# A change to a kernel

A Trainium2 kernel in raw Bass. Each change is traced through the code before it is run; then its result is given, and at the end why.

## The inputs

From the reference program:

~~~python
D_MODEL = 1024
BATCH = 1
SEQ = 256
DEPTH = 2
DEC_BATCH = 8
DEC_SEQ = 8
PAST_LEN = 2048
PAGE_SIZE = 128
GLA_HEADS = 4
GLA_DK = 64
GLA_DV = 128
GLA_LOWRANK = 16
GLA_GATE_NORMALIZER = 16.0
GLA_CHUNK = 16
GDN_HEADS = 4
GDN_DK = 128
GDN_DV = 128
GDN_CHUNK = 64
CONV_W = 4
GDN_CONV_DIM = GDN_HEADS * (2 * GDN_DK + GDN_DV)
MIX_WIDTH = GLA_HEADS * GLA_DV + GDN_HEADS * GDN_DV
D_FF_DENSE = 2816
N_EXPERTS = 8
TOP_K = 2
D_FF_EXPERT = 3584
N_DENSE = (DEPTH + 1) // 2
N_MOE = DEPTH // 2
EPS = 1e-6
_SIZES = (GLA_HEADS * GLA_DK, GLA_HEADS * GLA_DK, GLA_HEADS * GLA_DV, GLA_LOWRANK, GLA_HEADS * GLA_DV,
          GDN_CONV_DIM, GDN_HEADS, GDN_HEADS, GDN_HEADS * GDN_DV)
PROJ_DIM = int(sum(_SIZES))
SPLIT_IDX = tuple(int(s) for s in np.cumsum(_SIZES)[:-1])
kernel_name = 'hymba_gla_gdn_adaln_decoder_step'
~~~

The reference program's inputs, by name, type and shape:

~~~text
x_prompt: float32 [1, 256, 1024]
x_sample: float32 [8, 8, 1024]
c_prompt: float32 [1, 1024]
c_sample: float32 [8, 1024]
state_gla: float32 [2, 8, 4, 64, 128]
state_gdn: float32 [2, 8, 4, 128, 128]
state_conv: float32 [2, 8, 3, 1536]
w_ada: float32 [2, 1024, 6144]
b_ada: float32 [2, 6144]
norm_mix: float32 [2, 1024]
w_in: float32 [2, 1024, 3608]
w_gla_gate: float32 [2, 16, 256]
b_gla_gate: float32 [2, 256]
gla_norm: float32 [2, 128]
w_conv: float32 [2, 4, 1536]
a_log: float32 [2, 4]
dt_bias: float32 [2, 4]
gdn_norm: float32 [2, 128]
w_out: float32 [2, 1024, 1024]
norm_ffn: float32 [2, 1024]
w_ff_gate: float32 [1, 1024, 2816]
w_ff_up: float32 [1, 1024, 2816]
w_ff_down: float32 [1, 2816, 1024]
w_router: float32 [1, 1024, 8]
w_exp_gate: float32 [1, 8, 1024, 3584]
w_exp_up: float32 [1, 8, 1024, 3584]
w_exp_down: float32 [1, 8, 3584, 1024]
w_ada_final: float32 [1024, 2048]
b_ada_final: float32 [2048]
norm_final: float32 [1024]
~~~

## The kernel

This version passes the check below. Parts that the changes do not touch are left out, as marked.

~~~python
from contextlib import ExitStack
import numpy as np
import concourse.bass as bass
from concourse import mybir
ALU = mybir.AluOpType
ACT = mybir.ActivationFunctionType
AX = mybir.AxisListType
F32 = mybir.dt.float32
F32R = mybir.dt.float32r
BF16 = mybir.dt.bfloat16
I32 = mybir.dt.int32
P = 128
D = 1024
KD = D // P
TP, NSEQ, LSEQ = 256, 8, 8
TS = NSEQ * LSEQ
T = TP + TS
DEPTH = 2
NC_ = 1 + NSEQ
GH, GK, GV = 4, 64, 128
NH, NK = 4, 128
# ... lines 22 to 31 left out
HALF = KD * CH // 2
SLOTS = 8
PARTS = 5
# ... lines 35 to 40 left out
WORK = 14080
# ... lines 42 to 44 left out
TD = KD * T
FAR = 4096.0
TILES = [(0, P), (P, P), (TP, TS)]
LEVELS = [1, 2, 4, 8, 16, 32, 64]
H_ADA, H_IN, H_OUT, H_GU, H_DN = 8, (UNITS + 1) // 2, 2 * N_OUT, FD, 2 * KD
AT_IN = [H_ADA, H_ADA + H_IN + 3 * H_ADA + H_OUT + H_GU + H_DN]
AT_ADA = [0] + [a + H_IN + H_ADA * i for a in AT_IN for i in range(3)]
AT_OUT = [a + H_IN + 3 * H_ADA for a in AT_IN]
# ... lines 53 to 64 left out
MOE = list(moe_slots())
SPREAD = [(GATE, 1), (UP, 0), (UP, 1), (DOWN, 0)]
# ... lines 67 to 75 stand in the diff
    "gla_sstate": 2, "gla_state": 2, "gla_state_in": 32, "gla_tok": 6, "gla_tr": 3, "gla_vm": 4, "gx": 1, "hl_in": KD, "hl_out": KD, "la": 1,
    "out_mm": 8, "proj": 29, "proj_mm": 29, "small_mm": 1, "smallw_in": 16, "x_mix": 8, "xp_ready": 1,
# ... lines 78 to 120 left out
    put(b, CB, "before", np.tile((e[None, :] < e[:, None]).reshape(-1), (P, 1)))
    return f, b
def mid(ap, n):
    return ap.unsqueeze(1).to_broadcast([ap.shape[0], n, ap.shape[1]])
def last(ap, n):
    return ap.unsqueeze(len(ap.shape)).to_broadcast([*ap.shape, n])
def build(nc, A, O):
    ctx = ExitStack()
    with ctx:
        def sb(name, shape, dt=F32):
            return ctx.enter_context(nc.sbuf_tensor(name, shape, dt))
        def sem(name):
            return ctx.enter_context(nc.semaphore(name))
# ... lines 134 to 137 left out
        with ExitStack() as over:
            wscr = over.enter_context(nc.sbuf_tensor("wscr", [P, PARTS * HALF], F32))
# ... lines 140 to 150 left out
        rv8, rs8, rt8 = (sb(n, [P, 2 * NH]) for n in ("rv8", "rs8", "rt8"))
        gAB = sb("gate_ab", [P, 3 * 2 * NH])
        gX, gL, gEB, gG, gBE, gGC, gGL, gD, gEG, gDK, gBG = (
# ... lines 154 to 157 left out
        gEL = sb("g_expend", [P, NH * NSEQ])
# ... lines 159 to 165 left out
        def overlay(*wanted):
            with ExitStack() as over:
                return [over.enter_context(nc.sbuf_tensor(n, [P, size], dt)) for n, size, dt in wanted]
        W, hT_ = overlay(("work", WORK + TD, F32), ("hT", TD, F32))
        _, hh_, hl_ = overlay(("under_h", WORK, F32), ("hh", TD, F32R), ("hl", TD, F32R))
        fah_, fal_ = overlay(("ff_high", FD * T, F32R), ("ff_low", FD * T, F32R))
        hth_, htl_, oneh_, hgh_, hgl_, eath_, eatl_, _ = overlay(
            ("htok_high", 3 * D, F32R), ("htok_low", 3 * D, F32R), ("onehot", 3 * P, F32R), ("hg_high", 2 * D, F32R),
            ("hg_low", 2 * D, F32R), ("act_high", 2 * CH, F32R), ("act_low", 2 * CH, F32R), ("rest", 16, F32))
        _ = sb("region", [P, WORK + 2 * TD])
        hT, hh, hl = (t[:, :].rearrange("p (k t) -> p k t", k=KD) for t in (hT_, hh_, hl_))
        def w(at, n):
            return W[:, at:at + n]
        def v3(ap, a):
            return ap.rearrange("p (a b) -> p a b", a=a)
        def col(name):
            at, n = SM[name]
            return small[:, at:at + n]
        def cst(name, rows=P):
            at, n = CF[name]
            return cf[0:rows, at:at + n]
        def cbf(name, rows=P):
            at, n = CB[name]
            return cb[0:rows, at:at + n]
        ident, ones = cst("ident"), cst("ones")
        TL = 4 * T
        QK, V1, G1, ZT = w(0, TL), w(TL, TL), w(2 * TL, TL), w(3 * TL, TL)
        CV = w(4 * TL, 3 * TL)
        R = 7 * TL
        qk3, v13, g13, zt3, cv3 = v3(QK, 4), v3(V1, 4), v3(G1, 4), v3(ZT, 4), v3(CV, CT)
        LA = v3(w(R, 2 * T), 2)
        R1 = R + 2 * T
# ... lines 198 to 228 left out
        DS = w(R, NH * NSEQ * NK).rearrange("p (h s v) -> p h s v", h=NH, s=NSEQ)
        assert R + NH * NSEQ * NK <= WORK - 1024
# ... lines 231 to 241 stand in the diff
        ABANK = B[1]
        PBANK = (B[0], B[1], B[2], B[7])
# ... lines 244 to 262 left out
        def S(name):
            if name not in sems:
                sems[name] = sem(name)
            return sems[name]
        def after(eng, name, l, v):
            eng.wait_ge(S(name), PER_LAYER[name] * l + v)
# ... lines 269 to 303 left out
        def split_high(ac, n):
# ... lines 305 to 307 left out
            ac.activation(whi[:, part(n), 0:width(n)], raw[:, n % SLOTS, 0:width(n)], ACT.Copy).then_inc(S("w_high"), 1)
        def split_low(ve, n):
            ve.wait_ge(S("w_high"), NTH[n] + 1)
            ve.tensor_tensor(wlo[:, n % SLOTS, 0:width(n)], raw[:, n % SLOTS, 0:width(n)], whi[:, part(n), 0:width(n)],
                             ALU.subtract).then_inc(S("w_low"), 1)
        def width(n):
            return FD * P // 2 if AT_DN <= n < AT_DN + H_DN else HALF
        def parts(n):
# ... lines 316 to 327 stand in the diff
            def to(self, n):
                while self.next < len(SPLITS) and SPLITS[self.next] <= n:
                    self.one(self.eng, SPLITS[self.next])
                    self.next += 1
# ... lines 332 to 338 left out
        def again_high(ac, x, j):
            ac.wait_ge(*again_landed(x, j))
            ac.wait_ge(*again(x, j - R_PARTS))
            ac.activation(whi[:, j % R_PARTS, :], raw[:, j % R_SLOTS, :], ACT.Copy).then_inc(S("w_high"), 1)
# ... lines 343 to 351 left out
            def go(self, ins, name=None):
                name = name or self.name
                self.n[name] = self.n.get(name, 0) + 1
                ins.then_inc(S(name), 1)
            def do(self, ins, name=None):
                self.go(ins, name)
                self.eng.wait_ge(S(name or self.name), self.n[name or self.name])
# ... lines 359 to 362 left out
        def _(sp):
# ... lines 364 to 405 left out
        def _(po):
# ... lines 407 to 441 left out
        def _(pe):
            def mm(out, lhsT, rhs, start=True, stop=True, **k):
                return pe.matmul(out, lhsT, rhs, start=start, stop=stop, **k)
# ... lines 445 to 449 left out
            def heads_sum(tag, sq):
                pe.wait_ge(S(f"sq_{tag[0]}"), tag[1])
                q = v3(sq, 4)
                for h in range(4):
                    ins = mm(XB[0][32 * h:32 * h + 32, 0:T], ones[:, 0:32], q[:, h, :])
                ins.then_inc(S(f"ss_{tag[0]}"), 1)
            def heads_spread(tag):
                pe.wait_ge(S(f"rs_{tag[0]}"), tag[1])
                for h, f, t, bank, at in SPREAD_AT:
                    ins = mm(XB[bank][:, at:at + t - f], ident[:, 32 * h:32 * h + 1].to_broadcast([P, P]), rs[:, f:t])
                ins.then_inc(S(f"rsb_{tag[0]}"), 1)
# ... lines 461 to 479 left out
            def ada_turn(x):
                pe.wait_ge(S("ada_rows"), x + 1)
                for j in range(4):
                    ins = pe.transpose(ABANK[:, j * P:(j + 1) * P], AROW[:, j * P:(j + 1) * P], ident)
                ins.then_inc(S("ada_turned"), 1)
            ada(0, 0, 1, 2, 3)
            for l in range(DEPTH):
# ... lines 487 to 566 left out
                def gla_sample_values(p):
# ... lines 568 to 581 left out
                def gla_sample_state(h):
# ... lines 583 to 586 left out
                    for c, bank in enumerate((XB[2], XB[0])):
                        rows = slice(32 * c, 32 * c + 32)
                        ins = mm(bank[lo:lo + 64, :], GKDT[rows, p * P + lo:p * P + lo + 64], GVM[rows, :, :])
# ... lines 590 to 598 stand in the diff
                        ins.then_inc(S("dtr"), 1)
                    tri = cst("tri") if i < 2 else cst("tri_s", TS)
                    for h in range(NH):
                        ins = mm(NB[3][:, h * nt:(h + 1) * nt],
# ... lines 603 to 609 stand in the diff
                            ins = pe.transpose(NB[b][:, h * nt:(h + 1) * nt], src[0:nt, h * P:(h + 1) * P], ident[0:nt, 0:nt])
                        ins.then_inc(S("dtb"), 1)
                def products(i):
                    t0, nt = TILES[i]
                    after(pe, "dqkT", l, 2 * i + 2)
                    for bank, r0 in ((NB[1], 4), (NB[0], 0)):
                        for h in range(NH):
# ... lines 617 to 663 stand in the diff
                        after(pe, "gdn_state_in", l, 16)
                    for h in range(NH):
                        o = NB[1][0:nt, h * P:(h + 1) * P]
                        if i < 2:
                            ins = mm(o, DU[0:nt, h * nt:(h + 1) * nt], DVB[0:nt, h * P:(h + 1) * P], True, i == 0)
# ... lines 669 to 676 stand in the diff
                            ins = mm(o, DU[0:nt, h * nt:(h + 1) * nt], DVB[0:nt, h * P:(h + 1) * P], False, True,
                                     skip_group_check=True)
                            if h < NH - 1:
                                ins.then_inc(S("dvn_part"), 1)
                    ins.then_inc(S("dvn_mm"), 1)
                def state_part(DKD, DY):
                    for h in range(NH):
# ... lines 684 to 690 stand in the diff
                        state_part(DKD, DY)
                    for h in range(NH):
# ... lines 693 to 696 left out
                        if i == 2:
                            ins = mm(o, DY[:, h * P:(h + 1) * P], ident[:, TS:], False, True)
# ... lines 699 to 712 stand in the diff
                ada(x, 1)
# ... lines 714 to 718 left out
                products(0)
# ... lines 720 to 761 stand in the diff
                        after(pe, "gdn_sstate", l, h - 1)
# ... lines 763 to 769 stand in the diff
                    if j % 2 == 0:
# ... lines 771 to 835 left out
            for i in range(3):
                for j in range(i + 1):
                    rows = TILES[j][1]
# ... lines 839 to 841 left out
            for j in range(3):
                rows = TILES[j][1]
# ... lines 844 to 890 left out
            def beside(e, c, kind, b):
# ... lines 892 to 991 left out
        def _(ac):
            own = Own(ac, "act_own")
            def act(out, in_, func, **k):
                return ac.activation(out, in_, func, **k)
            def rsqrt_seed(tag, x=None, y=None):
                x = rv[:, :] if x is None else x
                y = rs[:, :] if y is None else y
                act(warm[:, :], warm[:, :], ACT.Abs_reciprocal_sqrt, bias=1.0)
                ac.wait_ge(S(f"var_{tag[0]}"), tag[1])
                act(y, x, ACT.Abs_reciprocal_sqrt).then_inc(S(f"rs0_{tag[0]}"), 1)
# ... lines 1002 to 1004 left out
            high = Split(ac, split_high)
            def ada_rows(x):
                ac.wait_ge(S("ada_mm"), 2 * x + 2)
                act(AROW, ABANK[:, :], ACT.Copy).then_inc(S("ada_rows"), 1)
# ... lines 1009 to 1028 left out
            for l in range(DEPTH):
# ... lines 1030 to 1038 left out
                act(LRT, B[0][0:AR, 0:T], ACT.Copy).then_inc(S("proj"), 1)
# ... lines 1040 to 1050 left out
                for u in range(UNITS - 1):
                    bank = PBANK[(u + 1) % 4]
                    after(ac, "proj_mm", l, u + 2)
                    if u < CT:
# ... lines 1055 to 1060 left out
                        act(XS[:, u % 4, :, CW - 1:], v3(bank[:, TP:T], NSEQ), ACT.Copy).then_inc(S("proj"), 1)
                    else:
                        act(dest[u], bank[:, 0:T], ACT.Silu if u >= 20 else ACT.Copy).then_inc(S("proj"), 1)
# ... lines 1064 to 1068 left out
                    if u == 3:
# ... lines 1070 to 1074 left out
                        act(v3(gEB[:, :], 3), v3(gAB[:, :], 3)[:, :, NH:2 * NH], ACT.Exp, scale=-1.0).then_inc(S("gact"), 1)
# ... lines 1076 to 1087 left out
                def gla_tokens(i):
                    nt = TILES[i][1]
                    after(ac, "gla_tr", l, i + 1)
                    act(GVT[0:nt, :], XB[0][0:nt, :], ACT.Copy).then_inc(S("gla_tok"), 1)
                    after(ac, "gla_ktr", l, i + 1)
                    act(GKDT[0:nt, :], XB[1][0:nt, 0:256], ACT.Copy).then_inc(S("gla_tok"), 1)
                def gla_result(i):
                    t0, nt = TILES[i]
                    after(ac, "gla_o_mm", l, i + 1)
                    if i < 2:
                        act(hT[:, 0:GH:2, t0:t0 + nt], v3(GOB[0][:, 0:2 * nt], 2), ACT.Copy)
                        act(hT[:, 1:GH:2, t0:t0 + nt], v3(GOB[1][:, 0:2 * nt], 2), ACT.Copy).then_inc(S("gla_o"), 1)
# ... lines 1100 to 1114 stand in the diff
                def turned_back(i):
                    t0, nt = TILES[i]
                    for b in range(2):
# ... lines 1118 to 1146 stand in the diff
                    act(hT[:, GH:, t0:t0 + nt], v3(NB[2][:, 0:4 * nt], 4), ACT.Copy).then_inc(S("do"), 1)
                gla_tokens(0)
# ... lines 1149 to 1157 left out
                gla_result(1)
                masks(1)
# ... lines 1160 to 1189 stand in the diff
                for j in range(KD):
                    if j % 2:
# ... lines 1192 to 1208 left out
            for u in range(6):
# ... lines 1210 to 1212 left out
                act(HTH[0:nt, i, 512 * c:512 * c + 512], B[2 + c][0:nt, :], ACT.Copy).then_inc(S("htok_high"), 1)
# ... lines 1214 to 1226 left out
            def beside(e, c, kind, b):
# ... lines 1228 to 1235 left out
                if c == 5 and (kind, b) == (UP, 0):
                    ac.wait_ge(S("e_wT_mm"), e + 1)
                    act(ONEWT, B[5][:, 0:T], ACT.Copy).then_inc(S("e_wT"), 1)
            for q, (kind, g, b) in enumerate(MOE):
                n = AT_MOE + q
                e, c = g // NCH, g % NCH
                if kind == GATE and b:
                    if g:
                        ac.wait_ge(S("e_tr"), g)
                        act(EATH[:, (g - 1) % 2, :], B[4][:, :], ACT.Copy).then_inc(S("e_turn_high"), 1)
# ... lines 1246 to 1287 left out
        def _(ve):
            own = Own(ve, "vec_own")
            do, go = own.do, own.go
            tt, ts, stt, cp = ve.tensor_tensor, ve.tensor_scalar, ve.scalar_tensor_tensor, ve.tensor_copy
# ... lines 1292 to 1296 left out
            def norm(t, shift, scale, ahead=None, phase=None, name=None):
                A_, B_ = md(scale), md(shift)
                hs, xs = (v[:, :, TP:].rearrange("p k (s u) -> p k s u", s=NSEQ) for v in (hT, xT))
# ... lines 1300 to 1331 left out
            def heads_square(tag, o, sq):
                do(tt(v3(sq, 4), o, o, ALU.mult), f"sq_{tag[0]}")
            def heads_root(tag):
                ve.wait_ge(S(f"ss_{tag[0]}"), tag[1])
                do(ts(rv[:, :], XB[0][:, 0:T], 1.0 / GV, EPS, ALU.mult, ALU.add), f"var_{tag[0]}")
                refine(tag, rs[:, :], rv[:, :], rt[:, :])
                go(cp(rt[:, 0:1], rs[:, 0:1]), f"rs_{tag[0]}")
            def heads_gate(o, gate, weight):
                do(stt(o, v3(gate, 4), weight, o, ALU.mult, ALU.mult))
            def heads_scale(tag, o, done, each):
                ve.wait_ge(S(f"rsb_{tag[0]}"), tag[1])
                for n, (h, f, t, bank, at) in enumerate(SPREAD_AT):
                    go(tt(o[:, h, f:t], o[:, h, f:t], XB[bank][:, at:at + t - f], ALU.mult),
                       done if n == 4 or each and n < 3 else None)
# ... lines 1346 to 1357 left out
            def ada_add(x):
                ve.wait_ge(S("ada_turned"), x + 1)
                turned = ABANK[:, :].rearrange("p (j g n) -> p j g n", j=4, g=4)[:, :, :, 0:NC_]
                do(tt(mod[:, 16 * x:16 * x + 16, :].rearrange("p (g j) n -> p j g n", g=4), turned,
                      last(bada[:, 16 * x:16 * x + 16].rearrange("p (g j) -> p j g", g=4), NC_), ALU.add), "ada_done")
                for name, at in (("nm0", 8), ("nf0", 32), ("nm1", 56), ("nf1", 80), ("nfin", 104)):
                    if 16 * x <= at < 16 * x + 16:
                        do(stt(md(at), md(at), 1.0, last(col(name), NC_), ALU.add, ALU.mult))
            ve.wait_ge(S("x_in"), 16)
            for l in range(DEPTH):
# ... lines 1368 to 1459 left out
                def gla_scored(i):
# ... lines 1461 to 1487 left out
                def spread(h):
                    if h == 0:
                        after(ve, "gla_tok", l, 6)
                    else:
                        after(ve, "gla_ss_mm", l, h)
                    do(tt(GVM[0:TS, :, :], mid(GVT[0:TS, h * P:(h + 1) * P], 4), last(cst("seq4", TS), GV), ALU.mult), "gla_vm")
                def decayed(p):
                    after(ve, "gla_o_mm", l, 3)
                    do(tt(GSS[p], GSS[p], last(v3(gEB_[:, :], 2)[:, p, :], GV), ALU.mult))
# ... lines 1497 to 1505 left out
                low.to(AT_IN[l] + 12)
# ... lines 1507 to 1526 stand in the diff
                    dx, dy = v3(DX[0:nt, 0:n4], 4), v3(DY[0:nt, 0:n4], 4)
# ... lines 1528 to 1536 left out
                    go(tt(v3(DKB[0:nt, :], 4), kn, last(gBG[0:nt, 4 * i:4 * i + 4], NK), ALU.mult))
# ... lines 1538 to 1544 stand in the diff
                    after(ve, "dkk", l, 2 * i + 1)
                    do(tt(DM[0:nt, 0:n4], NB[1][0:nt, 0:n4], DY[0:nt, 0:n4], ALU.mult))
                    m3 = v3(DM[0:nt, 0:n4], 4)
                    do(tt(m3, m3, last(gBE[0:nt, 4 * i:4 * i + 4], nt), ALU.mult))
# ... lines 1549 to 1582 stand in the diff
                    do(cp(DSP, v3(NB[3][:, :], 4)), "gdn_state")
# ... lines 1584 to 1593 stand in the diff
                    after(ve, "dw", l, 3)
                    w3 = v3(DMB[:, 0:n4], 4)
                    for h in range(NH):
                        if h >= 2:
                            after(ve, "dvn_part", l, h - 1)
                        own_w, own_q = (w(WQ_AT[h % 2] + x, NSEQ * (P + LSEQ)).rearrange("p (s u) -> p s u", s=NSEQ)[:, :, 0:LSEQ]
# ... lines 1600 to 1616 stand in the diff
                gla_carried(0)
# ... lines 1618 to 1621 left out
                normalize(1)
# ... lines 1623 to 1643 stand in the diff
                    vm = v3((D01, D34)[h % 2], 4)
                    go(tt(vm[0:TS, :, :], mid(DY[0:TS, h * P:(h + 1) * P], 4), last(cst("seq4", TS), NK), ALU.mult), "dvm")
                    do(tt(DS[:, h, :, :], DS[:, h, :, :], last(v3(gEL[:, :], 4)[:, h, :], NK), ALU.mult))
                def sample_state(h):
                    after(ve, "dss_mm", l, h + 1)
                    for c in range(2):
                        d = DS[:, h, 4 * c:4 * c + 4, :]
                        go(tt(d, d, v3(SBANK[h % 2][c][:, :], 4), ALU.add), "gdn_sstate" if c else None)
                o2, tag2 = hT[:, GH:, :], ("heads", 2 * l + 2)
                heads_square(tag2, o2, w(4 * TL, TL))
                low_parts(3 * l + 1, "hl_out", range(GH))
                heads_root(tag2)
                heads_gate(o2, ZT, col(f"gdnn{l}"))
                ada_add(x + 2)
                heads_scale(tag2, o2, "gdn_fin", True)
# ... lines 1659 to 1712 left out
            for u in range(6):
# ... lines 1714 to 1716 left out
                tt(HTL[0:nt, i, f], B[2 + c][0:nt, :], HTH[0:nt, i, f], ALU.subtract).then_inc(S("htok"), 1)
# ... lines 1718 to 1753 left out
            def beside(e, c, kind, b):
# ... lines 1755 to 1900 left out
~~~

## The check

Each version is built for the chip and then run in the instruction-level simulator with its race detector on. The run must end, and the outputs must be finite and agree with the reference within bounds. A version can fail by a data race, a semaphore race, a deadlock, NaN or inf, wrong values, a read of memory that it has not written, or a refusal by the build. The simulator fills memory that was never written with NaN and refuses most reads of bytes that still belong to an earlier tile.

## Change 1, to the kernel above

~~~diff
--- before.py
+++ after.py
@@ -67,9 +67,9 @@
 R_SLOTS, R_PARTS = 7, 3
 PER_LAYER = {
     "conv_done": 1, "conv_in": 16, "conv_out": 16, "cv_e": 12, "cv_raw": 12, "dat": 3, "dkk": 6, "dlog": 3,
-    "dmask": 3, "dmb": 34, "do": 3, "do_mm": 3, "dqd": 3, "dqk": 6, "dqkT": 6, "drow": 3, "drowe": 3, "ds_mm": 2,
-    "dsq": 6, "dss_mm": 4, "dtb": 6, "dtr": 9, "dtu": 34, "dtu_mm": 28, "dvm": 4, "dvn": 3, "dvn_mm": 3,
-    "dvn_part": 3, "dw": 3, "dw_mm": 3, "dwm": 4, "dy": 28, "dy_mm": 34, "g": 1, "gact": 1, "gam_mm": 1, "gamc": 1,
+    "dmask": 3, "dmb": 31, "do": 3, "do_mm": 3, "dqd": 3, "dqk": 6, "dqkT": 6, "drow": 3, "drowe": 3, "ds_mm": 2,
+    "dsq": 6, "dss_mm": 4, "dtb": 6, "dtr": 9, "dtu": 31, "dtu_mm": 26, "dvm": 4, "dvn": 3, "dvn_mm": 3,
+    "dvn_part": 3, "dw": 3, "dw_mm": 3, "dwm": 4, "dy": 26, "dy_mm": 31, "g": 1, "gact": 1, "gam_mm": 1, "gamc": 1,
     "gcols": 1, "gdn_done": 1, "gdn_fin": 4, "gdn_sstate": 4, "gdn_state": 2, "gdn_state_in": 16,
     "gdn_state_out": 32, "gexp": 1, "gla_arg": 3, "gla_at": 3, "gla_at_mm": 3, "gla_exp": 3, "gla_fin": 1,
     "gla_ktr": 3, "gla_o": 3, "gla_o_mm": 3, "gla_ops": 3, "gla_out": 48, "gla_s_mm": 2, "gla_ss_mm": 4,
@@ -231,11 +231,16 @@
         DSP = v3(w(512, NH * NK), NH)
         DSET = [[wscr[:, at + 512 * i:at + 512 * (i + 1)] for i in (0, 1, 2, 3, 4, 5, 7, 6, 8)] for at in (PARTS * HALF - 9 * 512, 0)]
         DTY = [v3(wscr[:, at + 512 * 5:at + 512 * 7], 2) for at in (PARTS * HALF - 9 * 512, 0)]
-        DY = DSET[0][7]
+        AT2, DU2 = R1 + 4736 - 256, DSET[1][8]
+        DT2, DY2, DX2 = w(AT2, 512), w(AT2 + 512, 256), w(R1, 256)
+        DSET.append([wscr[:, 9 * 512:10 * 512], wscr[:, 10 * 512:11 * 512], DSET[0][8], DT2[:, 256:], DU2[:, 256:], DT2, DU2, DY2, DX2])
+        DTY.append(v3(w(AT2, 1024), 2))
+        DVN = [DSET[0][7], DSET[1][7], DSET[0][5]]
+        DY = DVN[2]
         D01, D34 = w(0, 512), w(2 * TL, 512)
         WQ_AT = (WORK, WORK + NSEQ * P)
         NB, XB = (B[0], B[4], B[2], B[3]), (B[5], B[6], B[7])
-        IBANK = (NB[0:2], NB[2:4], NB[0:2])
+        IBANK = (NB[0:2], NB[2:4], XB[1:2])
         SBANK = ((B[3], B[4]), (B[1], B[2]))
         STATE_AT = (0, 1, 3, 4)
         OBANK = [B[5 + j % 2] if j else B[0] for j in range(KD)]
@@ -316,12 +321,20 @@
             return whi[:, part(n), 0:width(n)], wlo[:, n % SLOTS, 0:width(n)]
         def split_in(pe, n):
             pe.wait_ge(S("w_low"), NTH[n] + 1)
-        def levels_of(i):
-            return range(7 if i < 2 else 3)
-        def at_level(i, v, hs):
-            return (4 * v + 2 * i if i < 2 else 28 + 2 * v) + hs + 1
-        def at_update(i, v, hs):
-            return (4 * (v - 1) + 2 * i if i < 2 else 24 + 2 * (v - 1)) + hs + 1
+        def chains(v):
+            yield from ((i, hs, v) for i in range(2) for hs in range(2))
+            if 2 <= v < 2 + LEVELS[2]:
+                yield 2, 0, v - 2
+        def chain(i, hs):
+            nt = TILES[i][1]
+            heads = (2 * hs, 2 * hs + 1) if i < 2 else range(NH)
+            return nt, heads, slice(heads[0] * nt, (heads[-1] + 1) * nt), IBANK[i][hs]
+        LEVELS = (7, 7, 3)
+        STEPS = [x for v in range(7) for x in chains(v)]
+        AT_LEVEL = {x: n + 1 for n, x in enumerate(STEPS)}
+        AT_UPDATE = {x: n + 1 for n, x in enumerate(x for x in STEPS if x[2])}
+        FIRST = [x for x in STEPS if x[2] == 0]
+        AT_MASK = {x: n + 1 for n, x in enumerate(FIRST + [(i, hs, v + 1) for i, hs, v in STEPS if v + 1 < LEVELS[i]])}
         class Split:
             def __init__(self, eng, one):
                 self.eng, self.one, self.next = eng, one, 0
@@ -590,9 +603,9 @@
                     ins.then_inc(S("gla_ss_mm"), 1)
                 def turn(i):
                     t0, nt = TILES[i]
-                    if i == 1:
-                        after(pe, "dat", l, 1)
-                        after(pe, "drowe", l, 1)
+                    if i:
+                        after(pe, "dat", l, i)
+                        after(pe, "drowe", l, i)
                     for b in range(3):
                         for h in range(NH):
                             ins = pe.transpose(NB[b][0:nt, h * P:(h + 1) * P], cv3[:, 4 * b + h, t0:t0 + nt], ident)
@@ -603,7 +616,7 @@
                                  gG[0:nt, 4 * i + h:4 * i + h + 1].to_broadcast([nt, P]), tri)
                     ins.then_inc(S("drow"), 1)
                 def turn_back(i):
-                    nt, DT, DU = TILES[i][1], DSET[i % 2][5], DSET[i % 2][6]
+                    nt, DT, DU = TILES[i][1], DSET[i][5], DSET[i][6]
                     for b, src in enumerate((DT, DU)):
                         after(pe, "dqk", l, 2 * i + b + 1)
                         for h in range(NH):
@@ -617,47 +630,49 @@
                             kt = cv3[:, 4 + h, t0:t0 + nt]
                             ins = mm(bank[0:nt, h * nt:(h + 1) * nt], kt, cv3[:, r0 + h, t0:t0 + nt])
                         ins.then_inc(S("dkk"), 1)
-                def invert(group, beside):
-                    after(pe, "dat", l, group[-1] + 1)
-                    after(pe, "drowe", l, group[-1] + 1)
-                    for v in levels_of(group[0]):
-                        for i in group:
-                            nt = TILES[i][1]
-                            DMB, DT, DU, DY = DSET[i % 2][4:8]
-                            for hs in range(2):
-                                after(pe, "dmb", l, at_level(i, v, hs))
-                                if v:
-                                    after(pe, "dtu", l, at_level(i, v - 1, hs))
-                                for h in (2 * hs, 2 * hs + 1) if v > 1 else ():
-                                    o = (h % 2) * nt
-                                    pe.transpose(IBANK[i][hs][0:nt, o:o + nt], DU[0:nt, h * nt:(h + 1) * nt], ident[0:nt, 0:nt])
-                                for h in (2 * hs, 2 * hs + 1):
-                                    c = slice(h * nt, (h + 1) * nt)
-                                    o = 256 + (h % 2) * nt
-                                    if v:
-                                        ins = mm(IBANK[i][hs][0:nt, o:o + nt], DMB[0:nt, c], DU[0:nt, c])
-                                    else:
-                                        ins = pe.transpose(IBANK[i][hs][0:nt, o:o + nt], DMB[0:nt, c], ident[0:nt, 0:nt])
-                                ins.then_inc(S("dy_mm"), 1)
-                        for i in group if v else ():
-                            nt = TILES[i][1]
-                            DMB, DT, DU, DY = DSET[i % 2][4:8]
-                            for hs in range(2):
-                                after(pe, "dy", l, at_update(i, v, hs))
-                                for h in (2 * hs, 2 * hs + 1):
-                                    c = slice(h * nt, (h + 1) * nt)
-                                    o = (h % 2) * nt
-                                    ins = mm(IBANK[i][hs][0:nt, o:o + nt], DT[0:nt, c], DY[0:nt, c])
-                                ins.then_inc(S("dtu_mm"), 1)
+                def invert(beside):
+                    after(pe, "dat", l, 3)
+                    after(pe, "drowe", l, 3)
+                    for v in range(LEVELS[0]):
+                        for i, hs, x in chains(v):
+                            nt, heads, _, bank = chain(i, hs)
+                            DMB, DU = DSET[i][4], DSET[i][6]
+                            after(pe, "dmb", l, AT_MASK[i, hs, x])
+                            if x:
+                                after(pe, "dtu", l, AT_LEVEL[i, hs, x - 1])
+                            elif i == 2:
+                                after(pe, "gla_o", l, 3)
+                            for h in heads if x > 1 else ():
+                                o = (h - heads[0]) * nt
+                                pe.transpose(bank[0:nt, o:o + nt], DU[0:nt, h * nt:(h + 1) * nt], ident[0:nt, 0:nt])
+                            for h in heads:
+                                c = slice(h * nt, (h + 1) * nt)
+                                o = 256 + (h - heads[0]) * nt
+                                if x:
+                                    ins = mm(bank[0:nt, o:o + nt], DMB[0:nt, c], DU[0:nt, c])
+                                else:
+                                    ins = pe.transpose(bank[0:nt, o:o + nt], DMB[0:nt, c], ident[0:nt, 0:nt])
+                            ins.then_inc(S("dy_mm"), 1)
+                        for i, hs, x in chains(v):
+                            if x == 0:
+                                continue
+                            nt, heads, _, bank = chain(i, hs)
+                            DT, DY = DSET[i][5], DSET[i][7]
+                            after(pe, "dy", l, AT_UPDATE[i, hs, x])
+                            for h in heads:
+                                c = slice(h * nt, (h + 1) * nt)
+                                o = (h - heads[0]) * nt
+                                ins = mm(bank[0:nt, o:o + nt], DT[0:nt, c], DY[0:nt, c])
+                            ins.then_inc(S("dtu_mm"), 1)
                         beside(v)
-                    after(pe, "dtu", l, at_level(group[-1], levels_of(group[-1])[-1], 1))
+                    after(pe, "dtu", l, len(STEPS))
                 def keys(i):
-                    nt, DKB, DU = TILES[i][1], DSET[i % 2][1], DSET[i % 2][6]
+                    nt, DKB, DU = TILES[i][1], DSET[i][1], DSET[i][6]
                     for h in range(NH):
                         ins = mm(NB[0][:, h * nt:(h + 1) * nt], DKB[0:nt, h * P:(h + 1) * P], DU[0:nt, h * nt:(h + 1) * nt])
                     ins.then_inc(S("dw_mm"), 1)
                 def new_values(i):
-                    nt, DVB, DMB, DU = TILES[i][1], DSET[i % 2][0], DSET[i % 2][4], DSET[i % 2][6]
+                    nt, DVB, DMB, DU = TILES[i][1], DSET[i][0], DSET[i][4], DSET[i][6]
                     if i < 2:
                         after(pe, "dw", l, i + 1)
                     else:
@@ -669,8 +684,6 @@
                         if i == 1:
                             ins = mm(o, DMB[:, h * nt:(h + 1) * nt], DSP[:, h, :], False, True)
                         if i == 2:
-                            if h == 0:
-                                ada(x + 2, 4, 5)
                             after(pe, "dwm", l, h + 1)
                             for q in range(NSEQ):
                                 mm(NB[1][:, h * P:(h + 1) * P], w(WQ_AT[h % 2] + q * P, P), DS[:, h, q, :], q == 0, q == NSEQ - 1)
@@ -684,7 +697,7 @@
                         ins = mm(NB[3][:, h * P:(h + 1) * P], DKD[:, h * P:(h + 1) * P], DY[:, h * P:(h + 1) * P])
                     ins.then_inc(S("ds_mm"), 1)
                 def outputs(i):
-                    (t0, nt), DKD, DY = TILES[i], DSET[i % 2][2], DSET[i % 2][7]
+                    (t0, nt), DKD, DY = TILES[i], DSET[i][2], DVN[i]
                     after(pe, "dvn", l, i + 1)
                     after(pe, "dqd", l, i + 1)
                     if i == 0:
@@ -699,14 +712,16 @@
                     ins.then_inc(S("do_mm"), 1)
                     if i == 1:
                         state_part(DKD, DY)
-                def settled(i):
-                    after(pe, "gdn_state", l, i + 1)
-                    after(pe, "do", l, i + 1)
-                def samples_beside(v):
-                    if v in (1, 2):
-                        gla_sample_values(v - 1)
+                def beside(v):
+                    if 0 < v < 5:
+                        gla_sample_state(v - 1)
+                    if v == 1:
+                        ada_turn(x)
                     if v > 2:
-                        gla_sample_state(v - 3)
+                        ada(x + 1, v - 3)
+                    if v == 5:
+                        after(pe, "gla_sstate", l, 2)
+                        heads_sum(("heads", 2 * l + 1), QK)
                 gla_scores(0)
                 ada(x, 0)
                 turn(0)
@@ -720,42 +735,42 @@
                 ada(x, 4)
                 turn(1)
                 gla_values(1)
-                ada(x, 5, 6)
                 turn_back(1)
                 gla_scores(2)
                 products(1)
+                ada(x, 5)
+                turn(2)
+                gla_sample_values(0)
+                gla_sample_values(1)
+                ada(x, 6)
+                turn_back(2)
                 ada(x, 7)
-                invert((0, 1), samples_beside)
-                ada_turn(x)
+                products(2)
+                invert(beside)
                 keys(0)
-                heads_sum(("heads", 2 * l + 1), QK)
+                ada(x + 1, 4)
                 new_values(0)
-                ada(x + 1, 0, 1)
+                keys(1)
+                ada(x + 1, 5)
                 outputs(0)
-                ada(x + 1, 2)
-                settled(0)
-                keys(1)
                 heads_spread(("heads", 2 * l + 1))
+                ada(x + 1, 6)
+                after(pe, "gdn_state", l, 1)
                 new_values(1)
-                ada(x + 1, 3, 4)
+                keys(2)
+                ada(x + 1, 7)
+                after(pe, "do", l, 1)
                 outputs(1)
-                ada(x + 1, 5)
-                settled(1)
-                turn(2)
-                ada(x + 1, 6, 7)
-                turn_back(2)
-                products(2)
+                new_values(2)
                 ada_turn(x + 1)
-                invert((2,), lambda v: None)
+                after(pe, "do", l, 2)
+                outputs(2)
                 ada(x + 2, 0, 1, 2, 3)
-                keys(2)
-                new_values(2)
-                outputs(2)
-                ada(x + 2, 6, 7)
                 after(pe, "do", l, 3)
                 heads_sum(("heads", 2 * l + 2), w(4 * TL, TL))
+                ada(x + 2, 4, 5, 6, 7)
+                heads_spread(("heads", 2 * l + 2))
                 ada_turn(x + 2)
-                heads_spread(("heads", 2 * l + 2))
                 def sample_state(h):
                     after(pe, "dvm", l, h + 1)
                     if h >= 2:
@@ -763,7 +778,7 @@
                     vm = (D01, D34)[h % 2]
                     for c in range(2):
                         rows = slice(32 * c, 32 * c + 32)
-                        ins = mm(SBANK[h % 2][c][:, :], DSET[0][2][rows, h * P:(h + 1) * P], vm[rows, 0:512])
+                        ins = mm(SBANK[h % 2][c][:, :], DSET[2][2][rows, h * P:(h + 1) * P], vm[rows, 0:512])
                     ins.then_inc(S("dss_mm"), 1)
                 for j in range(KD):
                     n = AT_OUT[l] + j // 2
@@ -1100,15 +1115,13 @@
                     else:
                         act(hT[:, 0:GH, t0:t0 + nt], v3(XB[1][:, 0:GH * nt], 4), ACT.Copy).then_inc(S("gla_o"), 1)
                 def squares_qk(i):
-                    nt, DM, DMB = TILES[i][1], DSET[i % 2][3], DSET[i % 2][4]
+                    nt, (DM, DMB) = TILES[i][1], DSET[i][3:5] if i < 2 else DSET[i][5:7]
                     for b, dst in ((0, DM), (1, DMB)):
                         after(ac, "dtr", l, 3 * i + b + 1)
-                        if i == 2 and b == 0:
-                            after(ac, "gdn_state", l, i)
                         act(dst[0:nt, :], NB[b][0:nt, :], ACT.Square).then_inc(S("dsq"), 1)
                     rsqrt_seed(("qk", 3 * l + i + 1), rv8[0:nt, :], rs8[0:nt, :])
                 def masks(i):
-                    nt, DY, DX = TILES[i][1], DSET[i % 2][7], DSET[i % 2][8]
+                    nt, DY, DX = TILES[i][1], DSET[i][7], DSET[i][8]
                     after(ac, "dlog", l, i + 1)
                     own.go(act(DX[0:nt, 0:4 * nt], DX[0:nt, 0:4 * nt], ACT.Exp))
                     act(DY[0:nt, 0:4 * nt], DY[0:nt, 0:4 * nt], ACT.Exp).then_inc(S("dmask"), 1)
@@ -1118,29 +1131,29 @@
                         after(ac, "dtb", l, 2 * i + b + 1)
                         act(cv3[:, 4 * b:4 * b + 4, t0:t0 + nt], v3(NB[b][:, 0:4 * nt], 4), ACT.Copy).then_inc(S("dqkT"), 1)
                 def row_decay(i):
-                    nt, DX = TILES[i][1], DSET[i % 2][8]
+                    nt, DX = TILES[i][1], DSET[i][8]
                     after(ac, "dat", l, i + 1)
                     act(DX[:, 0:4 * nt], NB[3][:, 0:4 * nt], ACT.Exp).then_inc(S("drowe"), 1)
-                def invert(group, beside):
-                    for v in levels_of(group[0]):
-                        for i in group if v else ():
-                            nt, DY = TILES[i][1], DSET[i % 2][7]
-                            for hs in range(2):
-                                after(ac, "dy_mm", l, at_level(i, v, hs))
-                                c = slice(2 * hs * nt, (2 * hs + 2) * nt)
-                                if v > 1:
-                                    ins = act(DTY[i % 2][0:nt, :, c], v3(IBANK[i][hs], 2)[0:nt, :, 0:2 * nt], ACT.Copy)
-                                else:
-                                    ins = act(DY[0:nt, c], IBANK[i][hs][0:nt, 256:256 + 2 * nt], ACT.Copy)
-                                ins.then_inc(S("dy"), 1)
+                def invert(beside):
+                    for v in range(LEVELS[0]):
+                        for i, hs, x in chains(v):
+                            if x == 0:
+                                continue
+                            nt, _, c, bank = chain(i, hs)
+                            after(ac, "dy_mm", l, AT_LEVEL[i, hs, x])
+                            if x > 1:
+                                ins = act(DTY[i][0:nt, :, c], v3(bank, 2)[0:nt, :, 0:256], ACT.Copy)
+                            else:
+                                ins = act(DSET[i][7][0:nt, c], bank[0:nt, 256:512], ACT.Copy)
+                            ins.then_inc(S("dy"), 1)
                         beside(v)
                 def keys(i):
-                    n4, DMB = 4 * TILES[i][1], DSET[i % 2][4]
+                    n4, DMB = 4 * TILES[i][1], DSET[i][4]
                     after(ac, "dw_mm", l, i + 1)
                     act(DMB[:, 0:n4], NB[0][:, 0:n4], ACT.Copy, scale=-1.0).then_inc(S("dw"), 1)
                 def new_values(i):
                     after(ac, "dvn_mm", l, i + 1)
-                    act(DSET[i % 2][7], NB[1][:, :], ACT.Copy).then_inc(S("dvn"), 1)
+                    act(DVN[i], NB[1][:, :], ACT.Copy).then_inc(S("dvn"), 1)
                 def outputs(i):
                     t0, nt = TILES[i]
                     after(ac, "do_mm", l, i + 1)
@@ -1160,30 +1173,30 @@
                 turned_back(1)
                 gla_tokens(2)
                 row_decay(1)
-                ada_rows(x)
-                invert((0, 1), lambda v: gla_result(2) if v == 2 else None)
+                squares_qk(2)
+                gla_result(2)
+                masks(2)
+                turned_back(2)
+                row_decay(2)
+                invert(lambda v: ada_rows(x) if v == 0 else None)
+                rsqrt_seed(("heads", 2 * l + 1))
                 keys(0)
                 new_values(0)
-                rsqrt_seed(("heads", 2 * l + 1))
+                keys(1)
                 outputs(0)
-                keys(1)
                 new_values(1)
+                keys(2)
+                ada_rows(x + 1)
                 outputs(1)
-                squares_qk(2)
-                masks(2)
-                ada_rows(x + 1)
-                turned_back(2)
-                row_decay(2)
-                invert((2,), lambda v: None)
-                keys(2)
+                after(ac, "ds_mm", l, 2)
                 high.to(AT_OUT[l] + 1)
                 new_values(2)
                 outputs(2)
                 after(ac, "gla_fin", l, 1)
                 for k in range(GH):
                     act(hh[:, k, :], hT[:, k, :], ACT.Copy).then_inc(S("hh"), 1)
+                rsqrt_seed(("heads", 2 * l + 2))
                 ada_rows(x + 2)
-                rsqrt_seed(("heads", 2 * l + 2))
                 for h in range(NH):
                     after(ac, "gdn_fin", l, h + 1)
                     act(hh[:, GH + h, :], hT[:, GH + h, :], ACT.Copy).then_inc(S("hh"), 1)
@@ -1507,20 +1520,21 @@
                 operands(0)
                 low.to(AT_OUT[l] - 1)
                 after(ve, "proj", l, UNITS)
-                def masked(i, v, hs):
-                    nt, (DM, DMB) = TILES[i][1], DSET[i % 2][3:5]
+                def masked(i, hs, v):
+                    (nt, heads, c, _), (DM, DMB) = chain(i, hs), DSET[i][3:5]
+                    nh = len(heads)
                     if v:
-                        after(ve, "dy_mm", l, at_level(i, v - 1, hs))
-                    c = slice(2 * hs * nt, (2 * hs + 2) * nt)
+                        after(ve, "dy_mm", l, AT_LEVEL[i, hs, v - 1])
                     lev = v3(cbf("level", nt), 7)
-                    do(tt(v3(DMB[0:nt, c], 2), v3(DM[0:nt, c], 2), mid(lev[:, v, 0:nt], 2), ALU.mult), "dmb")
+                    do(tt(v3(DMB[0:nt, c], nh), v3(DM[0:nt, c], nh), mid(lev[:, v, 0:nt], nh), ALU.mult), "dmb")
                 def normalize(i):
-                    (t0, nt), (DVB, DKB, DKD, DM, DMB, DT, DU, DY, DX) = TILES[i], DSET[i % 2]
+                    (t0, nt), (DVB, DKB, DKD, DM, DMB, DT, DU, DY, DX) = TILES[i], DSET[i]
                     n4 = 4 * nt
                     gc = gGC[0:nt, 4 * i:4 * i + 4]
                     after(ve, "dsq", l, 2 * i + 2)
-                    go(ve.tensor_reduce(rv8[0:nt, 0:4], v3(DM[0:nt, :], 4), AX.X, ALU.add))
-                    do(ve.tensor_reduce(rv8[0:nt, 4:8], v3(DMB[0:nt, :], 4), AX.X, ALU.add))
+                    SQQ, SQK = (DM, DMB) if i < 2 else (DT, DU)
+                    go(ve.tensor_reduce(rv8[0:nt, 0:4], v3(SQQ[0:nt, :], 4), AX.X, ALU.add))
+                    do(ve.tensor_reduce(rv8[0:nt, 4:8], v3(SQK[0:nt, :], 4), AX.X, ALU.add))
                     do(ts(rv8[0:nt, :], rv8[0:nt, :], EPS, None, ALU.add), "var_qk")
                     after(ve, "drow", l, i + 1)
                     nu, nl = (cbf("neg_u"), cbf("neg_l")) if i < 2 else (cbf("neg_us", TS), cbf("neg_ls", TS))
@@ -1538,7 +1552,7 @@
                     after(ve, "dtr", l, 3 * i + 3)
                     go(tt(v3(DVB[0:nt, :], 4), v3(NB[2][0:nt, :], 4), last(gBE[0:nt, 4 * i:4 * i + 4], NK), ALU.mult))
                 def strict(i):
-                    (t0, nt), (DVB, DKB, DKD, DM, DMB, DT, DU, DY, DX) = TILES[i], DSET[i % 2]
+                    (t0, nt), (DVB, DKB, DKD, DM, DMB, DT, DU, DY, DX) = TILES[i], DSET[i]
                     n4 = 4 * nt
                     dx = v3(DX[0:nt, 0:n4], 4)
                     after(ve, "dmask", l, i + 1)
@@ -1549,34 +1563,32 @@
                     after(ve, "dkk", l, 2 * i + 2)
                     do(tt(cv3[0:nt, 8:12, t0:t0 + nt], v3(NB[0][0:nt, 0:n4], 4), dx, ALU.mult), "dat")
                     after(ve, "dtb", l, 2 * i + 2)
-                    for hs in range(2):
-                        masked(i, 0, hs)
-                        c = slice(2 * hs * nt, (2 * hs + 2) * nt)
-                        go(tt(v3(DT[0:nt, c], 2), mid(ident[0:nt, 0:nt], 2), v3(DMB[0:nt, c], 2), ALU.subtract))
+                    for hs in range(2 if i < 2 else 1):
+                        masked(i, hs, 0)
+                        _, heads, c, _ = chain(i, hs)
+                        nh = len(heads)
+                        go(tt(v3(DT[0:nt, c], nh), mid(ident[0:nt, 0:nt], nh), v3(DMB[0:nt, c], nh), ALU.subtract))
                     after(ve, "drowe", l, i + 1)
                     qd = cv3[:, 0:4, t0:t0 + nt]
                     go(tt(qd, qd, v3(DX[:, 0:n4], 4), ALU.mult), "dqd")
-                    if i < 2:
-                        do(cp(gEL[:, 4 * i:4 * i + 4], v3(DX[:, :], 4)[:, :, P - 1]))
-                    else:
+                    if i == 1:
+                        do(cp(gX[:, 0:4], v3(DX[:, :], 4)[:, :, P - 1]))
+                    if i == 2:
                         do(cp(v3(gEL[:, :], 4), v3(DX[:, 0:n4], 4)[:, :, LSEQ - 1:TS:LSEQ]))
-                def invert(group, beside):
-                    nlev = len(levels_of(group[0]))
-                    for v in range(nlev):
-                        for i in group:
-                            nt, (DT, DU) = TILES[i][1], DSET[i % 2][5:7]
-                            for hs in range(2):
-                                b = IBANK[i][hs]
-                                if v + 1 < nlev:
-                                    masked(i, v + 1, hs)
-                                c = slice(2 * hs * nt, (2 * hs + 2) * nt)
-                                if v == 0:
-                                    after(ve, "dy_mm", l, at_level(i, v, hs))
-                                    do(tt(v3(DU[0:nt, c], 2), mid(ident[0:nt, 0:nt], 2),
-                                          v3(b[0:nt, 256:256 + 2 * nt], 2), ALU.subtract), "dtu")
-                                    continue
-                                after(ve, "dtu_mm", l, at_update(i, v, hs))
-                                do(tt(DU[0:nt, c], DU[0:nt, c], b[0:nt, 0:2 * nt], ALU.subtract), "dtu")
+                def invert(beside):
+                    for v in range(LEVELS[0]):
+                        for i, hs, x in chains(v):
+                            (nt, heads, c, bank), DU = chain(i, hs), DSET[i][6]
+                            if x + 1 < LEVELS[i]:
+                                masked(i, hs, x + 1)
+                            if x == 0:
+                                nh = len(heads)
+                                after(ve, "dy_mm", l, AT_LEVEL[i, hs, 0])
+                                do(tt(v3(DU[0:nt, c], nh), mid(ident[0:nt, 0:nt], nh),
+                                      v3(bank[0:nt, 256:512], nh), ALU.subtract), "dtu")
+                                continue
+                            after(ve, "dtu_mm", l, AT_UPDATE[i, hs, x])
+                            do(tt(DU[0:nt, c], DU[0:nt, c], bank[0:nt, 0:256], ALU.subtract), "dtu")
                         beside(v)
                 def first_state():
                     after(ve, "ds_mm", l, 1)
@@ -1584,10 +1596,10 @@
                 def second_state():
                     after(ve, "ds_mm", l, 2)
                     for h in range(NH):
-                        ins = stt(DSP[:, h, :], DSP[:, h, :], gEL[:, 4 + h:5 + h], NB[3][:, h * P:(h + 1) * P], ALU.mult, ALU.add)
+                        ins = stt(DSP[:, h, :], DSP[:, h, :], gX[:, h:h + 1], NB[3][:, h * P:(h + 1) * P], ALU.mult, ALU.add)
                         go(ins) if h < NH - 1 else do(ins, "gdn_state")
                 def sample_rows():
-                    t0, DMB, n4 = TP, DSET[0][4], 4 * TS
+                    t0, DMB, n4 = TP, DSET[2][4], 4 * TS
                     after(ve, "gla_out", l, 48)
                     for h in range(2):
                         do(ve.memset(w(WQ_AT[h], NSEQ * P), 0.0))
@@ -1600,17 +1612,19 @@
                                         for x in (0, TS))
                         go(cp(own_q, v3(cv3[:, h, t0:t0 + TS], NSEQ)))
                         go(cp(own_w, v3(w3[:, h, :], NSEQ)), "dwm")
-                def samples_beside(v):
-                    if v == 0:
-                        gla_scored(2)
-                    if 1 < v < 6:
-                        spread(v - 2)
-                    if v in (3, 4):
-                        decayed(v - 3)
-                    if v == 4:
+                o1, tag1 = hT[:, 0:GH, :], ("heads", 2 * l + 1)
+                def beside(v):
+                    if v < 4:
+                        spread(v)
+                    if v == 1:
+                        ada_add(x)
+                    if v in (2, 3):
+                        decayed(v - 2)
+                    if v == 3:
                         added(0)
-                    if v == 6:
+                    if v == 5:
                         added(1)
+                        heads_square(tag1, o1, QK)
                 arguments(1)
                 gla_scored(0)
                 normalize(0)
@@ -1623,21 +1637,18 @@
                 gla_carried(1)
                 operands(2)
                 strict(1)
-                invert((0, 1), samples_beside)
-                o1, tag1 = hT[:, 0:GH, :], ("heads", 2 * l + 1)
-                after(ve, "gla_o", l, 3)
-                heads_square(tag1, o1, QK)
-                heads_root(tag1)
-                ada_add(x)
-                first_state()
-                heads_gate(o1, G1, col(f"glan{l}"))
-                second_state()
-                heads_scale(tag1, o1, "gla_fin", False)
+                gla_scored(2)
                 normalize(2)
                 strict(2)
+                after(ve, "gla_o", l, 3)
+                invert(beside)
+                heads_root(tag1)
+                heads_gate(o1, G1, col(f"glan{l}"))
+                first_state()
+                heads_scale(tag1, o1, "gla_fin", False)
+                sample_rows()
                 ada_add(x + 1)
-                invert((2,), lambda v: None)
-                sample_rows()
+                second_state()
                 low.to(AT_OUT[l] + 1)
                 after(ve, "do", l, 3)
                 def sample_values(h):
~~~

### Trace

1. The hunks in order.
- `PER_LAYER`: dmb, dtu and dy_mm go 34→31; dtu_mm and dy go 28→26.
- Buffers: a third `DSET` and `DTY`, `DVN`, and `IBANK[2] = XB[1:2]`.
- Helpers: `chains`, `chain`, `STEPS`, `AT_LEVEL`, `AT_UPDATE`, `AT_MASK`.
- PE: `turn` waits dat and drowe for i=1 and 2. `turn_back`, `invert`, `keys`, `new_values` and `outputs` use `DSET[i]`. `settled` goes. The main order moves turn(2), turn_back(2) and products(2) before one joint invert. `sample_state` reads `DSET[2][2]`.
- ScalarE: `squares_qk(2)` writes `DSET[2][5:7]` and loses its gdn_state wait. The masks, decay and invert changes follow, with a new order.
- VectorE: `masked`, `normalize`, `strict` (gX for chunk 1, gEL for samples), `invert`, `second_state`, `sample_rows`, `beside`, new order.

2. Counts. For v=0 and 1, `chains` gives 4 chains each; for v=2,3,4 it gives 5; for v=5,6 it gives 4. The sum is 31, so dy_mm and dtu at 31 agree. Steps with level 0 number 5, leaving 26 for dy and dtu_mm. Masks are 5 first ones plus 26 later ones, 31. The first masks are issued by strict(0), strict(1), strict(2) in the order (0,0),(0,1),(1,0),(1,1),(2,0), which is `FIRST`. The later ones follow `STEPS`. Counts close.

3. Places of the new set. T=320, TL=1280, R=8960, R1=9600, so AT2 = 9600+4480 = 14080 = WORK. `DT2` is W[14080:14592], `DY2` is 14592 to 14848, and `DTY[2]` spans to 15104, inside WORK+TD = 16640. `DTY[2][:, :, 0:256]` touches DT2[0:256] and DY2 only, so DM2 at DT2[256:] survives. In wscr, DSET[1] ends at 4608, and new slots 9 and 10 take 4608 to 5632. HALF depends on CH, which is left out; if PARTS*HALF is 10240, DSET[0] starts at 5632 and nothing overlaps. DX2 lies at R1, inside the DS area; the loader of DS and the GLA layout there are left out.

4. Aliases inside the sets. DKD2 is DSET[0][8], the DX of chunk 0. Its last reader is strict(0) on VectorE, and its new writer is normalize(2) on VectorE, later on that engine and behind several of its own `do` waits. The ScalarE writer, row_decay(0), was waited for by drowe. DU2 is `DSET[1][8]`, the DX of chunk 1, and DMB2 is its upper half. That needs a check of every user of DX1 against the first writer of DU2.

5. First writer of DU2. `squares_qk(2)` picks `DSET[i][5:7]`, so b=0 writes DT2 and b=1 runs `act(dst[0:nt, :], NB[b][0:nt, :], ACT.Square)` into DU2[0:64, 0:512]. Its wait is `after(ac, "dtr", l, 3 * i + b + 1)`, which is dtr 8. The ScalarE order is row_decay(1), then squares_qk(2), with nothing between them.

6. Last readers of DX1. In strict(1), VectorE does in order:
- `do(... "dat")`, raising dat to 2;
- the wait for dtb 4;
- masked(1,0,0), a DT write, masked(1,1,0), another DT write;
- the wait for drowe 2;
- `go(tt(qd, qd, v3(DX[:, 0:n4], 4), ALU.mult), "dqd")`, which reads all of DX1, 128 partitions by 512;
- `do(cp(gX[:, 0:4], v3(DX[:, :], 4)[:, :, P - 1]))`, which reads DX1 again.

Both reads come after the dat increment. dqd reaches 2 only at the first read's end, and the second read has its own later increment.

7. Does anything order step 6 before step 5? dtr 8 is raised by PE in turn(2) after the b=1 transposes. turn(2) waits `after(pe, "dat", l, i)` = 2 and `after(pe, "drowe", l, i)` = 2. dat 2 is raised before the VectorE reads. drowe 2 is raised by ScalarE itself and only allows them. The PE work ahead of turn(2) is turn_back(1), gla_scores(2), products(1) with dqkT 4, and ada(x, 5). `ada` and gla_scores are partly left out, but between dat 2 and the gX copy the printed VectorE code increments only dmb, its own counter and dqd. PE waits on dmb first in invert and on dqd first in outputs. The weight splitter has no call inside strict, so it gives no order either.

8. Run by hand. ScalarE finishes exp into DX1 and raises drowe to 2. PE passes both waits of turn(2), makes eight transposes to reach dtr 8, and ScalarE squares sample keys into DX1[0:64, :]. VectorE may at that time still be in masked(1,1,0) or in the qd product. The engines have separate streams and meet only through semaphores, as the Trainium skill's overview states, and it calls unsynchronised access to the same memory a real hazard. Partitions 0 to 63 of DX1 are read by VectorE and written by ScalarE with no order between them. Bad timing would scale qd of chunk 1 by squared keys and corrupt gX.

9. Was this covered before? Earlier squares_qk(2) followed `after(ac, "gdn_state", l, i)` and wrote DSET[0][3:5]. The removed wait also stood after all of strict(1), and no printed line replaces it.

10. Bank B[6] for chain 2. PE waits `after(pe, "gla_o", l, 3)` at level 0, after ScalarE has copied XB[1] in gla_result(2). `gla_sample_state` uses XB[2] and XB[0], so its printed banks are disjoint.

11. Deadlock. PE turn(2) precedes the sample values; squares_qk(2) ends on var_qk from normalize(2), which follows gla_scored(2), fed by gla_scores(2) issued before turn(2). gla_result(2) then needs the sample values, issued before turn_back(2). masks(2), turned_back(2) and products(2) chain forwards. No cycle shows.

12. Later reuse. sample_rows clears W[14080:16128], over DT2 and DY2, after VectorE has waited for every dtu_mm, so the PE reads are done. DVN[2] is DSET[0][5], last read by PE in chunk 0's final update, before keys. gX as a new home for the decay has readers in left-out lines, but its printed use is consistent.

13. Weighing. The counts, banks and order of waits hold on the printed lines. The DX1/DU2 alias is unordered on every schedule by its semaphores, and the race detector should meet it in the first layer. Wrong values are only possible under particular timing and rank below. The forecast is a data race between the ScalarE square of tile 2 and VectorE's reads of DX in strict(1).

Verdict before the run: it fails with a data race (chance of passing: 10 in 100).

### Result

The version failed with a data race.

~~~text
RaceCondition: Single-core race (core 0)
WRITE(wscr) without proper synchronization with prior op READ(wscr) which is DVE instruction #287, but this WRITE is only synchronized with DVE instructions through #282.
Prior Instruction I-16160 : DVE TensorTensor wait:S[drowe]>=2 out=[dt.float32@work_set+5248:[[16640, 128], [320, 4], [1, 128]]] in=[dt.float32@work_set+5248:[[16640, 128], [320, 4], [1, 128]], dt.float32@wscr_set+4096:[[10240, 128], [1, 512]]] op=AluOpType.mult  update:S[dqd]++1
Current Instruction I-13171 : ACT Activation wait:S[dtr]>=8 out=[dt.float32@wscr_set+4096:[[10240, 64], [1, 512]]] in=[dt.float32@bank4_set:[[512, 64], [1, 512]], 0, 1, 0] func=ActivationFunctionType.Square  update:S[dsq]++1
~~~

## Trying a fix

Steps 5 to 8 found this fault: ScalarE's square, released by dtr 8, writes DU2 at wscr+4096, while instruction #287, the qd product, still reads DX1 there. Synchronization reaches only #282, the dat product. The gX copy behind #287 also needs cover, so it moves ahead of the dqd increment.

~~~diff
--- before.py
+++ after.py
@@ -1119,4 +1119,6 @@
                     for b, dst in ((0, DM), (1, DMB)):
                         after(ac, "dtr", l, 3 * i + b + 1)
+                        if i == 2 and b == 1:
+                            after(ac, "dqd", l, 2)
                         act(dst[0:nt, :], NB[b][0:nt, :], ACT.Square).then_inc(S("dsq"), 1)
                     rsqrt_seed(("qk", 3 * l + i + 1), rv8[0:nt, :], rs8[0:nt, :])
@@ -1570,8 +1572,8 @@
                         go(tt(v3(DT[0:nt, c], nh), mid(ident[0:nt, 0:nt], nh), v3(DMB[0:nt, c], nh), ALU.subtract))
                     after(ve, "drowe", l, i + 1)
+                    if i == 1:
+                        do(cp(gX[:, 0:4], v3(DX[:, :], 4)[:, :, P - 1]))
                     qd = cv3[:, 0:4, t0:t0 + nt]
                     go(tt(qd, qd, v3(DX[:, 0:n4], 4), ALU.mult), "dqd")
-                    if i == 1:
-                        do(cp(gX[:, 0:4], v3(DX[:, :], 4)[:, :, P - 1]))
                     if i == 2:
                         do(cp(v3(gEL[:, :], 4), v3(DX[:, 0:n4], 4)[:, :, LSEQ - 1:TS:LSEQ]))
~~~

With the copy first, dqd 2 stands behind both reads of DX1, and ScalarE waits for it before writing DU2. Counts stay the same. strict(1) needs only drowe 2, dtb 4 and earlier work, all issued before this wait, so no cycle arises. The third dqd increment follows dsq and hence the wait. The remaining risk is a hidden fault, likeliest around DX2 inside the DS area, whose loader is left out. Chance of passing: 74 in 100.

The patched version deadlocked.

~~~text
DeadlockException: Deadlock detected!
simulate(): machine quiescent with 26 timeline(s) still parked — deadlock:
  core 0 I-128: parked on SemWait { wait: SyncWait { sync_type: semaphore, id: 113, ant_name: Some("ada_mm"), wait_mode: sem_ge_imm, wait_value: Some(5), wait_reg: None }, receive_overhead_ns: 0 }
  core 0 I-13216: parked on SemWait { wait: SyncWait { sync_type: semaphore, id: 169, ant_name: Some("dy_mm"), wait_mode: sem_ge_imm, wait_value: Some(19), wait_reg: None }, receive_overhead_ns: 8 }
  core 0 I-13218: parked on DeviceAcquire { device: Engine { engine: Activation, component: WAIT_STAGE }, role: OTHER, parts: DeviceParts { mask: 65535, mode: 0 } }
  core 0 I-13220: parked on DeviceAcquire { device: Engine { engine: Activation, component: WAIT_STAGE }, role: OTHER, parts: DeviceParts { mask: 65535, mode: 0 } }
[cut]
~~~

### A second try, on top of the first

The race is gone; a deadlock it hid now shows. `AT_LEVEL` makes dy_mm 19 step (0, 0, 4), so PE likely stops in `beside(3)`. There `spread(3)` on VectorE waits for gla_ss_mm 3, raised by `gla_sample_state(2)`, which likely waits for `added(0)` before reusing its banks; change 1 put `added(0)` behind `spread(3)`. It has to come before `spread(3)`; here it goes behind `spread(2)`, as it did before, at v == 2. The same slip stands further on: ScalarE calls `high.to(AT_OUT[l] + 1)` before `new_values(2)`. `AT_OUT[l]` shares raw slot n % SLOTS with part 0 of `ada(x + 2)`, and the ada_mm 5 wait suggests a loader that frees slots by halves. PE issues that half only after `outputs(2)`, which needs dvn 3. It belongs after `ada_turn(x + 1)`.

~~~diff
--- before.py
+++ after.py
@@ -764,7 +764,7 @@
                 new_values(2)
                 ada_turn(x + 1)
+                ada(x + 2, 0, 1, 2, 3)
                 after(pe, "do", l, 2)
                 outputs(2)
-                ada(x + 2, 0, 1, 2, 3)
                 after(pe, "do", l, 3)
                 heads_sum(("heads", 2 * l + 2), w(4 * TL, TL))
@@ -1623,5 +1623,5 @@
                     if v in (2, 3):
                         decayed(v - 2)
-                    if v == 3:
+                    if v == 2:
                         added(0)
                     if v == 5:
~~~

At v == 2, added(0) follows decayed(0) and needs only the two states that PE issues by beside(2), so spread(3) can be met. The moved ada half needs ada_add(x + 1), which stands behind sample_rows and so behind nothing later than new_values(2); it uses only ABANK. No count changes. Left-out loaders of DS and the weights may still hold a wait in the old order, or a race past the first stall. Chance of passing: 66 in 100.

The patched version passed the check.

The run met no race and no deadlock in the simulator; it was not run on a chip. It does not test either hunk of the second try alone, so the moved `ada` half is not proven needed. That half, the bank wait in `gla_sample_state` and the claim "it uses only ABANK" rest on left-out lines. The patch cures the race. It gives up overlap of the second square with the end of `strict(1)`, and holds `outputs(2)` behind four `ada` parts.

## Why change 1 failed

The race was found rightly. The deciding rule, that engines meet only through semaphores, is in the Trainium skill's architecture overview, which calls unsynchronised access to the same memory a real hazard. Before the change, `after(ac, "gdn_state", l, i)` and the squares' place in `DSET[0][3:5]` protected these lines.

The deadlock has its own rule: in an engine's in-order stream, an instruction that releases another engine must not stand behind a wait that is met only by work which that engine does after the release. Before the change `added(0)` stood at v == 4 and `spread(3)` at v == 5. The change moved the spreads two levels earlier and `added(0)` only one, so `added(0)` fell behind `spread(3)`, which waits for `gla_sample_state(2)`. That PE waits there for `added(0)` is likely but not shown, since the first lines of `gla_sample_state` are left out. By the same rule, four parts of `ada(x + 2)` stood before `new_values(2)` on PE until the change put them after `outputs(2)`.

The trace in hindsight. Steps 5 to 7 decided the race. Step 11 is where the trace fell short: it followed the chain only as far as `products(2)` and concluded "No cycle shows", without comparing the `beside` orders of PE and VectorE inside `invert`, nor where `ada(x + 2)` stands against `high.to(AT_OUT[l] + 1)`. Step 13 carried this on when it said that the order of waits holds on the printed lines. The first message hid this, because the race stopped the run first.

Recounted: 31 steps, 26 updates, AT2 14080, and dtr 8 as the b=1 increment of tile 2. The row of 10240 in the first message settles step 3's condition on PARTS*HALF, which rested on left-out lines. Step 12's other readers of `gX` and step 3's users of the `R1` area stay left out. The patched version keeps the decay in `gX` and `DX2` at `R1`, and the check did not object to either.

To carry over. When a new buffer aliases an old one, or a late wait such as the one on `gdn_state` is removed, list every reader of the old bytes that comes after the increment the new writer's chain rests on, here the two reads of `DX` after `dat`. When work beside a loop moves to other levels, pair both engines' orders level by level: here the spreads moved by two and `added(0)` by one.
